# Feed-forward hidden blocks turned to channel-major by 32x32 Vector transposes and SBUF-to-SBUF DMAs instead of TensorE transposes

A Trainium2 kernel in Tile, reviewed for correctness before it was run.

## The reference

~~~python
import math
import jax
import jax.numpy as jnp
from jax import lax
import numpy as np
D_MODEL = 2048
BATCH = 1
SEQ = 256
DEPTH = 2
MEM_LEN = 256
CHUNK = 64
CONV_K = 4
NORM_EPS = 1e-6
L2_EPS = 1e-6
N_EVEN = (DEPTH + 1) // 2
N_ODD = DEPTH // 2
A_HEADS = 8
A_DK = 128
A_DV = D_MODEL // 2 // A_HEADS
A_QK = A_HEADS * A_DK
A_V = A_HEADS * A_DV
B_HEADS = 8
B_DK = 128
B_DV = D_MODEL // 2 // B_HEADS
B_QK = B_HEADS * B_DK
B_V = B_HEADS * B_DV
HY_SIZES = (A_QK, A_QK, A_V, A_V, B_QK, B_QK, B_V, B_V, B_HEADS, B_HEADS)
HY_PROJ = sum(HY_SIZES)
HY_MIX = A_V + B_V
SSD_DINNER = 2 * D_MODEL
SSD_HEADDIM = 64
SSD_HEADS = SSD_DINNER // SSD_HEADDIM
SSD_GROUPS = 8
SSD_DSTATE = 128
SSD_CONV_DIM = SSD_DINNER + 2 * SSD_GROUPS * SSD_DSTATE
SSD_PROJ = SSD_DINNER + SSD_CONV_DIM + SSD_HEADS
XA_HEADS = 4
XA_HEAD_DIM = 128
XA_DIM = XA_HEADS * XA_HEAD_DIM
D_FF = ((8 * D_MODEL + 3 * 256 - 1) // (3 * 256)) * 256
kernel_name = 'hybrid_hgrn2_gdn_ssd_trunk'
def _split(t, sizes):
    idx = [int(s) for s in np.cumsum(sizes)[:-1]]
    return jnp.split(t, idx, axis=-1)
def rmsnorm(x, w):
    xf = x.astype(jnp.float32)
    y = xf * lax.rsqrt(jnp.mean(xf * xf, axis=-1, keepdims=True) + NORM_EPS)
    return (y * w.astype(jnp.float32)).astype(x.dtype)
def heads(t, n):
    return t.reshape(t.shape[0], t.shape[1], n, -1)
def l2norm(t):
    return t * lax.rsqrt(jnp.sum(t * t, axis=-1, keepdims=True) + L2_EPS)
def gated_head_norm(o, w, gate):
    y = o * lax.rsqrt(jnp.mean(o * o, axis=-1, keepdims=True) + NORM_EPS)
    y = y.reshape(o.shape[0], o.shape[1], -1)
    return y * w.astype(jnp.float32) * jax.nn.silu(gate)
def causal_depthwise_conv(x, w):
    k_len, ch = w.shape
    return lax.conv_general_dilated(
        x, w.astype(x.dtype)[:, None, :], window_strides=(1,), padding=[(k_len - 1, 0)],
        dimension_numbers=('NWC', 'WIO', 'NWC'), feature_group_count=ch)
def _to_chunks(t):
    b, s, h, d = t.shape
    return t.reshape(b, s // CHUNK, CHUNK, h, d).transpose(1, 0, 3, 2, 4)
def _to_chunks_scalar(t):
    b, s, h = t.shape
    return t.reshape(b, s // CHUNK, CHUNK, h).transpose(1, 0, 3, 2)
def _from_chunks(t):
    nc, b, h, c, d = t.shape
    return t.transpose(1, 0, 3, 2, 4).reshape(b, nc * c, h, d)
def hgrn2_chunked(q, k, v, log_f):
    bsz, _, nh, dk = q.shape
    dv = v.shape[-1]
    qc, kc, vc = _to_chunks(q), _to_chunks(k), _to_chunks(v)
    gcum = jnp.cumsum(_to_chunks(log_f), axis=3)
    causal = jnp.tril(jnp.ones((CHUNK, CHUNK), bool))
    def step(state, inp):
        q_, k_, v_, g_ = inp
        diff = g_[:, :, :, None, :] - g_[:, :, None, :, :]
        decay = jnp.exp(jnp.where(causal[:, :, None], diff, -jnp.inf))
        attn = jnp.einsum('bhik,bhjk,bhijk->bhij', q_, k_, decay)
        o = jnp.einsum('bhij,bhjv->bhiv', attn, v_) + \
            jnp.einsum('bhik,bhkv->bhiv', q_ * jnp.exp(g_), state)
        g_last = g_[:, :, -1:, :]
        state = state * jnp.exp(g_last[:, :, 0, :])[..., None] + \
            jnp.einsum('bhjk,bhjv->bhkv', k_ * jnp.exp(g_last - g_), v_)
        return state, o
    s0 = jnp.zeros((bsz, nh, dk, dv), jnp.float32)
    _, o = lax.scan(step, s0, (qc, kc, vc, gcum))
    return _from_chunks(o)
def gated_delta_chunked(q, k, v, beta, g):
    bsz, _, nh, dk = q.shape
    dv = v.shape[-1]
    qc, kc, vc = _to_chunks(q), _to_chunks(k), _to_chunks(v)
    bc = _to_chunks_scalar(beta)
    gam = jnp.cumsum(_to_chunks_scalar(g), axis=-1)
    lower = jnp.tril(jnp.ones((CHUNK, CHUNK), bool))
    strict = jnp.tril(jnp.ones((CHUNK, CHUNK), jnp.float32), -1)
    decay = jnp.exp(jnp.where(lower, gam[..., :, None] - gam[..., None, :], -jnp.inf))
    kb = kc * bc[..., None]
    a_mat = jnp.einsum('zbhik,zbhjk->zbhij', kb, kc) * decay * strict
    eye = jnp.eye(CHUNK, dtype=jnp.float32)
    t_mat = lax.linalg.triangular_solve(eye + a_mat, jnp.broadcast_to(eye, a_mat.shape),
                                        left_side=True, lower=True, unit_diagonal=True)
    w = jnp.einsum('zbhij,zbhjk->zbhik', t_mat, kb * jnp.exp(gam)[..., None])
    u = jnp.einsum('zbhij,zbhjv->zbhiv', t_mat, vc * bc[..., None])
    qk = jnp.einsum('zbhik,zbhjk->zbhij', qc, kc) * decay
    q_dec = qc * jnp.exp(gam)[..., None]
    g_last = gam[..., -1]
    k_dec = kc * jnp.exp(g_last[..., None] - gam)[..., None]
    def step(state, inp):
        w_, u_, qk_, qd_, kd_, gl_ = inp
        v_new = u_ - jnp.einsum('bhck,bhkv->bhcv', w_, state)
        o = jnp.einsum('bhck,bhkv->bhcv', qd_, state) + jnp.einsum('bhij,bhjv->bhiv', qk_, v_new)
        state = state * jnp.exp(gl_)[..., None, None] + jnp.einsum('bhck,bhcv->bhkv', kd_, v_new)
        return state, o
    s0 = jnp.zeros((bsz, nh, dk, dv), jnp.float32)
    _, o = lax.scan(step, s0, (w, u, qk, q_dec, k_dec, g_last))
    return _from_chunks(o)
def ssd_chunked(x, dt, a_neg, b_in, c_in):
    bsz, seq, nh, hp = x.shape
    ng, ns = b_in.shape[2], b_in.shape[3]
    nr = nh // ng
    nc = seq // CHUNK
    xc = (x * dt[..., None]).reshape(bsz, nc, CHUNK, ng, nr, hp).transpose(1, 0, 2, 3, 4, 5)
    ac = (dt * a_neg).reshape(bsz, nc, CHUNK, ng, nr).transpose(1, 0, 3, 4, 2)
    bc = b_in.reshape(bsz, nc, CHUNK, ng, ns).transpose(1, 0, 2, 3, 4)
    cc = c_in.reshape(bsz, nc, CHUNK, ng, ns).transpose(1, 0, 2, 3, 4)
    acum = jnp.cumsum(ac, axis=-1)
    lower = jnp.tril(jnp.ones((CHUNK, CHUNK), bool))
    lmat = jnp.exp(jnp.where(lower, acum[..., :, None] - acum[..., None, :], -jnp.inf))
    cb = jnp.einsum('zbign,zbjgn->zbgij', cc, bc)
    y_diag = jnp.einsum('zbgrij,zbjgrp->zbigrp', cb[:, :, :, None] * lmat, xc)
    decay_states = jnp.exp(acum[..., -1:] - acum).transpose(0, 1, 4, 2, 3)
    chunk_states = jnp.einsum('zbjgn,zbjgrp->zbgrpn', bc, xc * decay_states[..., None])
    chunk_decay = jnp.exp(acum[..., -1])
    def step(h, inp):
        st, dec = inp
        return h * dec[..., None, None] + st, h
    h0 = jnp.zeros((bsz, ng, nr, hp, ns), jnp.float32)
    _, h_prev = lax.scan(step, h0, (chunk_states, chunk_decay))
    y_off = jnp.einsum('zbign,zbgrpn->zbigrp', cc, h_prev) * \
        jnp.exp(acum).transpose(0, 1, 4, 2, 3)[..., None]
    y = (y_diag + y_off).transpose(1, 0, 2, 3, 4, 5)
    return y.reshape(bsz, seq, nh, hp)
def hgrn2_gdn_mixer(u, w_in, lb, hgrn_norm, gdn_conv_w, gdn_a_log, gdn_dt_bias, gdn_norm, w_out):
    proj = jnp.matmul(u, w_in).astype(jnp.float32)
    a_q, a_f, a_i, a_g, b_q, b_k, b_v, b_g, b_beta, b_a = _split(proj, HY_SIZES)
    lb = lb.astype(jnp.float32)
    log_f = jnp.log(lb + (1.0 - lb) * jax.nn.sigmoid(a_f))
    k_a = (1.0 - lb) * jax.nn.sigmoid(-a_f)
    o_a = hgrn2_chunked(heads(jax.nn.silu(a_q), A_HEADS), heads(k_a, A_HEADS),
                        heads(a_i, A_HEADS), heads(log_f, A_HEADS))
    o_a = gated_head_norm(o_a, hgrn_norm, a_g)
    qkv = jax.nn.silu(causal_depthwise_conv(jnp.concatenate([b_q, b_k, b_v], axis=-1), gdn_conv_w))
    q_b, k_b, v_b = _split(qkv, (B_QK, B_QK, B_V))
    q_b = l2norm(heads(q_b, B_HEADS)) * (B_DK ** -0.5)
    k_b = l2norm(heads(k_b, B_HEADS))
    beta = jax.nn.sigmoid(b_beta)
    g = -jnp.exp(gdn_a_log.astype(jnp.float32)) * jax.nn.softplus(b_a + gdn_dt_bias.astype(jnp.float32))
    o_b = gated_delta_chunked(q_b, k_b, heads(v_b, B_HEADS), beta, g)
    o_b = gated_head_norm(o_b, gdn_norm, b_g)
    return jnp.matmul(jnp.concatenate([o_a, o_b], axis=-1), w_out.astype(jnp.float32))
def mamba2_mixer(u, w_in, conv_w, conv_b, dt_bias, a_log, d_skip, norm_w, w_out):
    proj = jnp.matmul(u, w_in).astype(jnp.float32)
    z, xbc, dt_raw = _split(proj, (SSD_DINNER, SSD_CONV_DIM, SSD_HEADS))
    xbc = jax.nn.silu(causal_depthwise_conv(xbc, conv_w) + conv_b.astype(jnp.float32))
    xs, b_in, c_in = _split(xbc, (SSD_DINNER, SSD_GROUPS * SSD_DSTATE, SSD_GROUPS * SSD_DSTATE))
    bsz, seq, _ = u.shape
    dt = jax.nn.softplus(dt_raw + dt_bias.astype(jnp.float32))
    a_neg = -jnp.exp(a_log.astype(jnp.float32))
    xh = xs.reshape(bsz, seq, SSD_HEADS, SSD_HEADDIM)
    y = ssd_chunked(xh, dt, a_neg,
                    b_in.reshape(bsz, seq, SSD_GROUPS, SSD_DSTATE),
                    c_in.reshape(bsz, seq, SSD_GROUPS, SSD_DSTATE))
    y = (y + d_skip.astype(jnp.float32)[:, None] * xh).reshape(bsz, seq, SSD_DINNER)
    y = rmsnorm(y * jax.nn.silu(z), norm_w)
    return jnp.matmul(y, w_out.astype(jnp.float32))
def memory_cross_attention(h, m, wq, wk, wv, wo):
    bsz, seq, _ = h.shape
    q = jnp.matmul(h, wq).reshape(bsz, seq, XA_HEADS, XA_HEAD_DIM)
    k = jnp.matmul(m, wk).reshape(bsz, m.shape[1], XA_HEADS, XA_HEAD_DIM)
    v = jnp.matmul(m, wv).reshape(bsz, m.shape[1], XA_HEADS, XA_HEAD_DIM)
    s = jnp.einsum('bshd,bmhd->bhsm', q.astype(jnp.float32), k.astype(jnp.float32)) * (XA_HEAD_DIM ** -0.5)
    p = jax.nn.softmax(s, axis=-1)
    o = jnp.einsum('bhsm,bmhd->bshd', p, v.astype(jnp.float32)).reshape(bsz, seq, XA_DIM)
    return jnp.matmul(o, wo.astype(jnp.float32))
def swiglu(h, w_gate, w_up, w_down):
    return jnp.matmul(jax.nn.silu(jnp.matmul(h, w_gate)) * jnp.matmul(h, w_up), w_down)
def _normal(key, shape, scale):
    return scale * jax.random.normal(key, shape, jnp.float32)
def _dense(key, shape):
    return _normal(key, shape, shape[-2] ** -0.5)
def _gain(key, shape):
    return 1.0 + _normal(key, shape, 0.02)
def _dt_bias(key, shape):
    dt = jnp.exp(jax.random.uniform(key, shape, jnp.float32, math.log(1e-3), math.log(1e-1)))
    return dt + jnp.log(-jnp.expm1(-dt))
def _a_log(key, shape):
    return jnp.log(jax.random.uniform(key, shape, jnp.float32, 1.0, 16.0))
def setup_inputs(seed: int = 0) -> dict:
    key = jax.random.key(seed)
    ks = jax.random.split(key, 32)
    return {
        'x': _normal(ks[0], (BATCH, SEQ, D_MODEL), 1.0),
        'mem': _normal(ks[1], (BATCH, MEM_LEN, D_MODEL), 1.0),
        'norm_mix': _gain(ks[2], (DEPTH, D_MODEL)),
        'norm_xattn': _gain(ks[3], (DEPTH, D_MODEL)),
        'norm_mem': _gain(ks[4], (DEPTH, D_MODEL)),
        'norm_ffn': _gain(ks[5], (DEPTH, D_MODEL)),
        'norm_final': _gain(ks[6], (D_MODEL,)),
        'hy_w_in': _dense(ks[7], (N_EVEN, D_MODEL, HY_PROJ)),
        'hgrn_lb_logits': _normal(ks[8], (N_EVEN + 1, A_QK), 0.1),
        'hgrn_norm': _gain(ks[9], (N_EVEN, A_V)),
        'gdn_conv_w': _normal(ks[10], (N_EVEN, CONV_K, B_QK + B_QK + B_V), CONV_K ** -0.5),
        'gdn_a_log': _a_log(ks[11], (N_EVEN, B_HEADS)),
        'gdn_dt_bias': _dt_bias(ks[12], (N_EVEN, B_HEADS)),
        'gdn_norm': _gain(ks[13], (N_EVEN, B_V)),
        'hy_w_out': _dense(ks[14], (N_EVEN, HY_MIX, D_MODEL)),
        'ssd_w_in': _dense(ks[15], (N_ODD, D_MODEL, SSD_PROJ)),
        'ssd_conv_w': _normal(ks[16], (N_ODD, CONV_K, SSD_CONV_DIM), CONV_K ** -0.5),
        'ssd_conv_b': _normal(ks[17], (N_ODD, SSD_CONV_DIM), 0.02),
        'ssd_dt_bias': _dt_bias(ks[18], (N_ODD, SSD_HEADS)),
        'ssd_a_log': _a_log(ks[19], (N_ODD, SSD_HEADS)),
        'ssd_d': 1.0 + _normal(ks[20], (N_ODD, SSD_HEADS), 0.1),
        'ssd_norm': _gain(ks[21], (N_ODD, SSD_DINNER)),
        'ssd_w_out': _dense(ks[22], (N_ODD, SSD_DINNER, D_MODEL)),
        'xa_wq': _dense(ks[23], (DEPTH, D_MODEL, XA_DIM)),
        'xa_wk': _dense(ks[24], (DEPTH, D_MODEL, XA_DIM)),
        'xa_wv': _dense(ks[25], (DEPTH, D_MODEL, XA_DIM)),
        'xa_wo': _dense(ks[26], (DEPTH, XA_DIM, D_MODEL)),
        'ffn_w_gate': _dense(ks[27], (DEPTH, D_MODEL, D_FF)),
        'ffn_w_up': _dense(ks[28], (DEPTH, D_MODEL, D_FF)),
        'ffn_w_down': _dense(ks[29], (DEPTH, D_FF, D_MODEL)),
    }
def reference(x, mem, norm_mix, norm_xattn, norm_mem, norm_ffn, norm_final,
              hy_w_in, hgrn_lb_logits, hgrn_norm, gdn_conv_w, gdn_a_log, gdn_dt_bias, gdn_norm, hy_w_out,
              ssd_w_in, ssd_conv_w, ssd_conv_b, ssd_dt_bias, ssd_a_log, ssd_d, ssd_norm, ssd_w_out,
              xa_wq, xa_wk, xa_wv, xa_wo, ffn_w_gate, ffn_w_up, ffn_w_down):
    lower_bounds = jnp.cumsum(jax.nn.softmax(hgrn_lb_logits.astype(jnp.float32), axis=0), axis=0)
    h = x
    for layer in range(DEPTH):
        u = rmsnorm(h, norm_mix[layer])
        if layer % 2 == 0:
            e = layer // 2
            mix = hgrn2_gdn_mixer(u, hy_w_in[e], lower_bounds[e], hgrn_norm[e], gdn_conv_w[e],
                                  gdn_a_log[e], gdn_dt_bias[e], gdn_norm[e], hy_w_out[e])
        else:
            o = layer // 2
            mix = mamba2_mixer(u, ssd_w_in[o], ssd_conv_w[o], ssd_conv_b[o], ssd_dt_bias[o],
                               ssd_a_log[o], ssd_d[o], ssd_norm[o], ssd_w_out[o])
        h = h + mix.astype(h.dtype)
        xa = memory_cross_attention(rmsnorm(h, norm_xattn[layer]), rmsnorm(mem, norm_mem[layer]),
                                    xa_wq[layer], xa_wk[layer], xa_wv[layer], xa_wo[layer])
        h = h + xa.astype(h.dtype)
        ff = swiglu(rmsnorm(h, norm_ffn[layer]), ffn_w_gate[layer], ffn_w_up[layer], ffn_w_down[layer])
        h = h + ff.astype(h.dtype)
    return rmsnorm(h, norm_final)
_drawn_inputs = setup_inputs
def setup_inputs(seed=0):
    import zlib
    import numpy as np
    out = dict(_drawn_inputs(seed))
    spreads = {}
    factors = {'norm_xattn': 8.0,
     'norm_mem': 8.0,
     'norm_ffn': 2.794,
     'norm_final': 2.785,
     'hgrn_lb_logits': 8.0,
     'hgrn_norm': 5.421,
     'gdn_norm': 5.556,
     'ssd_conv_b': 3.218,
     'ssd_norm': 4.342}
    for name, (base, spread) in spreads.items():
        noise = np.random.default_rng([zlib.crc32(name.encode()), seed]).standard_normal(out[name].shape)
        drawn = base * np.exp(spread * noise) if base else spread * noise
        out[name] = jnp.asarray(drawn.astype(out[name].dtype))
    for name, factor in factors.items():
        out[name] = (out[name] * factor).astype(out[name].dtype)
    return out
~~~

## The kernel before

This version passed the check below.

Parts that the change does not touch are left out, as marked.

~~~python
from contextlib import ExitStack
import numpy as np
import concourse.bass as bass
import concourse.tile as tile
from concourse import mybir
from concourse._compat import with_exitstack
F32 = mybir.dt.float32
F32R = mybir.dt.float32r
U32 = mybir.dt.uint32
I32 = mybir.dt.int32
AF = mybir.ActivationFunctionType
ALU = mybir.AluOpType
AX = mybir.AxisListType
PSUM = bass.MemoryType.PSUM
P = 128
D = 2048
T = 256
KT = D // P
DFF = 5632
EPS = 1e-6
COLS = {}
_n = 0
# ... lines 23 to 28 left out
NCOLS = _n
C_ID, C_GT, C_LE = 0, 128, 256
C_SUM, C_REST, C_HALF = 384, 512, 640
C_LV = 768
LEVELS = (1, 2, 4, 8, 16, 32, 64)
BLOCKS = {
# ... lines 35 to 46 left out
FIRST = {}
# ... lines 48 to 52 left out
BUFS = {"b2": 4, "tmp": 2, "sm": 2}
NCST = C_LV + 128 * len(LEVELS)
# ... lines 55 to 63 left out
def trunk(ctx: ExitStack, tc: tile.TileContext, A: dict, out: bass.AP):
    nc = tc.nc
    pe, act, dve, pool = nc.tensor, nc.scalar, nc.vector, nc.gpsimd
    cp = ctx.enter_context(tc.tile_pool(name="const", bufs=1))
    wp = ctx.enter_context(tc.tile_pool(name="w", bufs=4))
    up = ctx.enter_context(tc.tile_pool(name="u", bufs=16))
    mp = ctx.enter_context(tc.tile_pool(name="m", bufs=1))
    dp = ctx.enter_context(tc.tile_pool(name="d", bufs=1, space=bass.MemoryType.DRAM))
    pa = ctx.enter_context(tc.tile_pool(name="pa", bufs=4, space=PSUM))
    pt = ctx.enter_context(tc.tile_pool(name="pt", bufs=1, space=PSUM))
    pm = ctx.enter_context(tc.tile_pool(name="pm", bufs=3, space=PSUM))
    cols = cp.tile([P, NCOLS], F32, name="cols")
    nc.scalar.dma_start(cols[:, 0:KT], A["cols"][:, 0:KT])
    warm = cp.tile([P, 1], F32, name="warm")
    pool.memset(warm, 1.0)
    act.activation(warm, warm, AF.Square)
    cst = cp.tile([P, C_LV], F32, name="cst")
    ident = cst[:, C_ID:C_ID + P]
    le = cst[:, C_LE:C_LE + P]
    eps = cp.tile([P, 1], F32, name="eps")
    pool.memset(eps, EPS)
    gt, csum, rest, half = (cst[:, c:c + P] for c in (C_GT, C_SUM, C_REST, C_HALF))
    ones = cp.tile([P, 1], F32, name="ones")
# ... lines 87 to 89 left out
    def constants_in():
        later(nc.sync.dma_start(cst[:, 0:C_SUM], A["cst"][:, 0:C_SUM]))
        nc.gpsimd.dma_start(cst[:, C_SUM:], A["cst"][:, C_SUM:C_LV])
        later(nc.sync.dma_start(cols[:, KT:], A["cols"][:, KT:]))
    def col(name, i=0, n=1):
        o = COLS[name][0] + i
# ... lines 96 to 102 left out
    def t4(tag, shape, dt=F32):
        return mp.tile(shape, dt, name=tag, tag=tag, bufs=BUFS.get(tag, 1))
    def psb(shape=None):
        return pm.tile(shape or [P, 512], F32, name="mx", tag="mx")
    def log_exp_tables():
        tc.keep_in_program_order(act.preload_act_table_set("natural_log_exp_and_others"))
    def rsqrt(o, x, n, eps=EPS):
        shape = list(o.shape)
        tag = "b2" if shape[-1] > 8 else "sm"
        v, w = t4(tag, shape), t4(tag, shape)
        if isinstance(eps, float):
            dve.tensor_scalar(v, x, 1.0 / n, eps, op0=ALU.mult, op1=ALU.add)
        else:
            stt(v, x, 1.0 / n, eps, ALU.mult, ALU.add)
        dve.tensor_scalar(o.bitcast(I32), v.bitcast(I32), -0.5, float(0x5F3759DF), op0=ALU.mult, op1=ALU.add)
        for _ in range(3):
            tt(dve, w, o, o, ALU.mult)
            stt(w, w, -0.5, v, ALU.mult, ALU.mult)
            stt(o, w, 1.5, o, ALU.add, ALU.mult)
    def split(hi, lo, src):
        act.copy(hi, src)
        tt(dve, lo, src, hi.bitcast(F32), ALU.subtract)
    def wtiles(W, k0, nk, n0, n):
        step = 1024 // n
        name, layer = W
        t = FIRST[name, k0, n0, n]
        for kg in range(0, nk, step):
            raw = wp.tile([P, step, n], F32, name="wr", tag="wr", bufs=4)
            nc.sync.dma_start(raw, A[name][layer, t + kg // step].rearrange("p (k n) -> p k n", n=n))
            wh = wp.tile([P, step, n], F32R, name="wh", tag="wh")
            wl = wp.tile([P, step, n], F32R, name="wl", tag="wl")
            split(wh, wl, raw)
            for kk in range(step):
                yield kg + kk, wh[:, kk, :], wl[:, kk, :]
    def wstat(W, n0, u):
        acc = pa.tile([P, T], F32, name="acc", tag="acc")
        raw = wp.tile([P, KT, 64], F32, name="wr", tag="wr", bufs=4)
        nc.sync.dma_start(raw, A[W[0]][W[1], FIRST[W[0], 0, n0, 64]].rearrange("p (k n) -> p k n", n=64))
        for k in range(KT):
            if k % 8 == 0:
                w = wp.tile([P, 8, 2, 64], F32R, name="wh", tag="wh")
                split(w[:, :, 0], w[:, :, 1], raw[:, k:k + 8])
            for i, x in enumerate(u[k // 4]):
                mm(acc, w[:, k % 8].rearrange("p a n -> p (a n)"), x[:, k % 4, :], k == 0 and i == 0,
                   k == KT - 1 and i == 1)
        return acc
    stream, waiting = [], []
    def later_in_stream(ins, n):
        waiting.append((len(stream) + n - 1, ins))
    def xstat(W, n0, n, u, *rows):
        accs = [pa.tile([P, n], F32, name="acc", tag="acc") for _ in range(2)]
        rows = rows or ((0, KT),)
        nk = sum(r[1] for r in rows)
        tiles = (t[1:] for r in rows for t in wtiles(W, *r, n0, n))
        for k, (wh, wl) in enumerate(tiles):
            for a in range(2):
                xh = u[k // 4][0][:, k % 4, a * P:(a + 1) * P]
                xl = u[k // 4][1][:, k % 4, a * P:(a + 1) * P]
                mm(accs[a], xh, wh, k == 0, False)
                mm(accs[a], xh, wl, False, False)
                stream.append(mm(accs[a], xl, wh, False, k == nk - 1))
                for at, ins in waiting:
                    if at == len(stream) - 1:
                        behind(ins, stream[-1])
        return accs
    def utiles():
        return (up.tile([P, 4, T], F32R, name="u", tag="u"), up.tile([P, 4, T], F32R, name="u", tag="u"))
    class Lazy(list):
        def __init__(self, make):
            super().__init__()
            self.make = make
        def __getitem__(self, i):
            while len(self) <= i:
                self.make(len(self))
            return super().__getitem__(i)
    class SquareSum:
        def __init__(self):
            self.s = cp.tile([P, T], F32, name="ss", tag="ss", bufs=2)
            self.first = True
        def add(self, src):
            for i in range(2):
                q = t4("b2", [P, 2, T])
                act.activation(q, src[:, 2 * i:2 * i + 2], AF.Square)
                if self.first:
                    tt(dve, self.s, q[:, 0], q[:, 1], ALU.add)
                    self.first = False
                else:
                    tt(dve, q[:, 0], q[:, 0], q[:, 1], ALU.add)
                    tt(dve, self.s, self.s, q[:, 0], ALU.add)
        def column(self, n):
            r = cp.tile([P, 2], F32, name="r", tag="r", bufs=2)
            ps = psb([P, 2])
            for a in range(2):
                mm(ps[:, a:a + 1], self.s[:, a * P:(a + 1) * P], ones)
            rsqrt(r, ps, n)
            return r
    class Norm:
        def __init__(self, gain, load, r):
            self.gain = gain
            self.load = load
            self.u = Lazy(self.block)
            self.r = r
        def block(self, nb):
            src = self.load(nb)
            hi, lo = utiles()
            for c in range(4):
                g = col(self.gain[0], self.gain[1] + nb * 4 + c)
                act.activation(hi[:, c], src[:, c], AF.Copy, scale=g)
                stt(lo[:, c], src[:, c], g, hi[:, c].bitcast(F32), ALU.mult, ALU.subtract)
            self.u.append((hi, lo))
        def column(self):
            if callable(self.r):
                self.r = self.r()
            return self.r
    h = [cp.tile([P, 2, 512], F32, name=f"h{nb}") for nb in range(4)]
    def turned(src, i, ps=None, late=0):
        if ps is None:
            ps = psb([P, 2, T])
        for x in range(2):
            c = 2 * i + x
            for a in range(2):
                ins = pe.transpose(ps[:, x, a * P:(a + 1) * P], src[a][:, c * P:(c + 1) * P], ident)
                if late:
                    later_in_stream(ins, late)
        return ps
    class RowNorm:
        def __init__(self, gain):
            self.gain = gain
            self.u = []
            self.ss = cp.tile([P, 2, 4], F32, name="rss", tag="rss", bufs=2)
            self.r = None
        def block(self, nb, src, late=0):
            op = utiles()
            hi, lo = op
            for i in range(2):
                ps = turned((src[:, 0], src[:, 1]), i, None, late)
                for x in range(2):
                    c = 2 * i + x
                    g = col(self.gain[0], self.gain[1] + nb * 4 + c)
                    act.activation(hi[:, c], ps[:, x], AF.Copy, scale=g)
                    stt(lo[:, c], ps[:, x], g, hi[:, c].bitcast(F32), ALU.mult, ALU.subtract)
            self.u.append(op)
            self.squares(nb, src)
        def squares(self, nb, src):
            for a in range(2):
                act.activation(t4("b2", [P, 512]), src[:, a], AF.Square, accum_out=self.ss[:, a, nb:nb + 1])
        def column(self):
            if self.r is None:
                self.r = cp.tile([P, 2], F32, name="r", tag="r", bufs=2)
                s = t4("sm", [P, 2])
                dve.tensor_reduce(s, self.ss, axis=AX.X, op=ALU.add)
                rsqrt(self.r, s, D)
            return self.r
    def blk(W, nb):
        return W[nb * 512:(nb + 1) * 512, :].rearrange("(k p) t -> p k t", p=P)
    def behind(ins, other):
        tc.add_manual_dep(getattr(ins, "ins", ins), getattr(other, "ins", other).name, mybir.DependencyInfo(
            mybir.DependencyClass.NoSync, mybir.DependencyReason.DATA), reason="order")
    def project(W, u, rows, done=None, parts=None):
        for nb in range(3 if parts else 4):
            for a, acc in enumerate(xstat(W, nb * 512, 512, u, *rows)):
                hb = h[nb][:, a]
                tt(dve, hb, hb, acc, ALU.add)
                if parts:
                    parts(nb, a, 0, 512)
            if done:
                done(nb)
    def project_by_token(W, u, k0, nk, parts, done):
        t = FIRST[W[0], k0, 3 * 512, 512]
        w = []
        for i in range(nk // 2):
            raw = wp.tile([P, 2, 512], F32, name="wr", tag="wr", bufs=4)
            nc.sync.dma_start(raw, A[W[0]][W[1], t + i].rearrange("p (k n) -> p k n", n=512))
            if i < 2:
                wh, wl = (t4(tag, [P, 2, 512], F32R) for tag in (("X", "cv"), ("tmp", "tmp"))[i])
            else:
                wh, wl = (wp.tile([P, 2, 512], F32R, name=tag, tag=tag) for tag in ("wh", "wl"))
            split(wh, wl, raw)
            w.append((wh, wl))
        for a, c, n in ((0, 0, 512), (1, 0, 256), (1, 256, 256)):
            acc = pa.tile([P, n], F32, name="acc", tag="acc")
            for k in range(nk):
                wh, wl = (x[:, k % 2, c:c + n] for x in w[k // 2])
                xh, xl = (x[:, k % 4, a * P:(a + 1) * P] for x in u[k // 4])
                mm(acc, xh, wh, k == 0, False)
                mm(acc, xh, wl, False, False)
                mm(acc, xl, wh, False, k == nk - 1)
            hb = h[3][:, a, c:c + n]
            tt(dve, hb, hb, acc, ALU.add)
            parts(3, a, c, n)
            if c + n == 512:
                done(a)
    def softplus(o, x, shape):
        e = t4("b2", shape)
        w = t4("b2", shape)
        c = t4("b2", shape)
        act.activation(e, x, AF.Abs)
        act.activation(e, e, AF.Exp, scale=-1.0)
        dve.tensor_scalar(w, e, 1.0, None, op0=ALU.add)
        dve.tensor_scalar(c, w, -1.0, None, op0=ALU.add)
        tt(dve, c, e, c, ALU.subtract)
        act.activation(w, w, AF.Ln)
        act.activation(e, w, AF.Exp, scale=-1.0)
        tt(dve, c, c, e, ALU.mult)
        tt(dve, c, c, w, ALU.add)
        stt(o, x, 0.0, c, ALU.max, ALU.add)
    def conv(c, x, w):
        act.activation(c, x, AF.Copy, scale=w[:, 3:4])
        for s in range(1, 4):
            stt(c[:, s:T], x[:, 0:T - s], w[:, 3 - s:4 - s], c[:, s:T], ALU.mult, ALU.add)
    def evict(o, accs, r, func):
        with tc.high_priority():
            for a in range(2):
                act.activation(o[a], accs[a], func, scale=r[:, a:a + 1])
                if func == AF.Sigmoid:
                    stt(o[a], accs[a], r[:, a:a + 1], o[a], ALU.mult, ALU.mult)
    def rows(N, W, n0, func=AF.Copy, first=None):
        accs = xstat(W, n0, 512, N.u)
        if first:
            first()
        r = N.column()
        o = t4("raw", [P, 2, 512])
        o = [o[:, 0], o[:, 1]]
        evict(o, accs, r, func)
        return o
    def columns(N, W, n0, func=AF.Copy, first=None, late=0):
        o = rows(N, W, n0, func, first)
        for i in range(2):
            yield i, turned(o, i, pt.tile([P, 2, T], F32, name="tn", tag="tn"), late)
    def heads_by_token(N, W, n0, c0):
        s = t4("w", [P, T])
        act.copy(s, wstat(W, n0, N.u))
        ps = psb([P, 2, P])
        for a in range(2):
            pe.transpose(ps[:, a], s[:, a * P:(a + 1) * P], ident)
        o = t4("b2", [P, 2, 64 - c0])
# ... lines 339 to 341 left out
    def decays(gs, h0, pool_e):
        gs, gr = gs
        R, E = t4("tmp", [P, 4, 2, P]), t4(pool_e, [P, 4, 3, P])
        nc.gpsimd.dma_start(R, gr[h0:h0 + 4].partition_broadcast(P))
        s = gs[:, :, h0:h0 + 4].rearrange("p c m -> p m c")
        by64 = lambda x, c: x.rearrange("p m a (c i) -> p m (a c) i", i=64) if c == 4 else \
            x.rearrange("p m (c i) -> p m c i", i=64)
        tt(dve, by64(E[:, :, 0:2], 4), by64(R, 4), s[:, :, 0:4].unsqueeze(3).to_broadcast([P, 4, 4, 64]), ALU.add)
# ... lines 350 to 353 left out
    def decay_parts(gT, n):
        gr, gd = t4("b2", [n, 2, P]), dp.tile([n, 2, P], F32, name=f"rows{n}")
# ... lines 356 to 373 left out
    def head_norm(o_ps, gate, yT, eps):
        ms = cp.tile([P, 2, 4], F32, name="hms", tag="hms", bufs=1)
# ... lines 376 to 388 left out
    def head_out(yT, norm, g, home=None):
        hi, lo = home or utiles()
        for m in range(4):
            w = col(norm, g * 4 + m)
            ps = yT[m // 2][:, m % 2, :]
            act.activation(hi[:, m, :], ps, AF.Copy, scale=w)
            stt(lo[:, m, :], ps, w, hi[:, m, :].bitcast(F32), ALU.mult, ALU.subtract)
        return hi, lo
    def operand_home():
        o = up.tile([P, 2, 512], F32, name="uf", tag="u")
        pool.memset(o[:, 0, 0:1], 0.0)
        return o
    def gate_rows(N, W, n0, func=AF.Silu, tag="gate", n=512):
        o = t4(tag, [P, 2, 512]) if isinstance(tag, str) else tag
        for c in range(0, 512, n):
            accs = xstat(W, n0 + c, n, N.u)
            evict([o[:, a, c:c + n] for a in range(2)], accs, N.column(), func)
        return o
    def hybrid(N, nxt):
        W = ("hy_w_in", 0)
# ... lines 409 to 412 left out
        def small_heads():
# ... lines 414 to 416 left out
            na = cp.tile([P, 8], F32, name="na8")
# ... lines 418 to 424 left out
        def conv_in(j, g, o):
            for i, ps in columns(N, W, 4096 + 1024 * j + 512 * g, first=constants_in if (j, g) == (1, 0) else None,
                                 late=6 if (j, g) == (2, 1) else 0):
                for x in range(2):
                    m = 2 * i + x
                    conv(o[:, m, :], ps[:, x], col("gdn_conv", 4 * (8 * j + 4 * g + m), 4))
        d_m, d_x = [dp.tile([8, P + 1, P], F32, name=f"scratch{i}", tag=f"scratch{i}") for i in range(2)]
# ... lines 432 to 436 left out
        def levels_in():
            later(nc.sync.dma_start(lv[:, 0:len(LEVELS)], A["cst"][:, C_LV:NCST].rearrange("p (l n) -> p l n", n=P)))
            zero = t4("b2", [P, 4, P])
            pool.memset(zero, 0.0)
# ... lines 441 to 443 left out
        def gdn(g):
            kq = t4("kq", [P, 4, 2, T])
            nps = psb([P, 2, 2, 4])
            E = None
            for j, dst in ((1, 0), (0, 1)):
# ... lines 449 to 452 left out
                elif not j:
                    E = decays(heads[0], 4 * g, "D")
# ... lines 455 to 481 left out
            M = t4("MD", [P, 4, 3, P])
            for m in range(4):
# ... lines 484 to 486 left out
                mm(p1, kq[:, m, 0, P:T], kq[:, m, :, P:T])
                b0, b1 = rk[:, 0, m:m + 1], rk[:, 1, m:m + 1]
                stt(M[:, m, 0:2], p0[:, 0], b0, E[:, m, 0:2], ALU.mult, ALU.mult)
                stt(M[:, m, 2], p1[:, 0], b1, E[:, m, 2], ALU.mult, ALU.mult)
                stt(E[:, m, 0:2], p0[:, 1], b0, E[:, m, 0:2], ALU.mult, ALU.mult)
                stt(E[:, m, 2], p1[:, 1], b1, E[:, m, 2], ALU.mult, ALU.mult)
            for a in range(2):
                nc.gpsimd.dma_start(square(d_m, a), M[:, :, 2 * a, :])
            U = t4("b2", [64, 16, 16])
# ... lines 496 to 506 left out
            X = t4("X", [P, 2, 4, P])
            XT = t4("XT", [P, 2, 4, P])
# ... lines 509 to 512 left out
            for a in range(2):
                dve.transpose(flat(XT[:, a]), flat(X[:, a]))
            for li, s in enumerate(LEVELS):
                if s < 16:
                    continue
                mb = lv[:, li, :].unsqueeze(1).to_broadcast([P, 4, P])
                for a in range(2):
                    B = t4("b2", [P, 4, P])
                    tt(dve, B, M[:, :, 2 * a, :], mb, ALU.mult)
                    ps = psb([P, 4, P])
                    for m in range(4):
                        ins = mm(ps[:, m], B[:, m], XT[:, a, m])
                        if (s, a, m) == (16, 0, 0):
                            inverse.append(ins)
                    R = t4("b2", [P, 4, P])
# ... lines 528 to 532 left out
                    if s == 16:
                        dve.transpose(flat(XT[:, a]), flat(X[:, a]))
                    elif s == 32:
                        for b in (0, 64):
                            dve.transpose(XT[b + 32:b + 64, a, :, b:b + 32], X[b:b + 32, a, :, b + 32:b + 64])
            w = t4("w", [P, 2, 4, P])
            ps = psb([P, 4, P])
# ... lines 540 to 561 left out
        def hgrn(g):
# ... lines 563 to 574 left out
            for i, ps in columns(N, W, 512 * g, AF.Sigmoid):
                act.copy(kq[:, 1, 2 * i:2 * i + 2], ps)
            gate = gate_rows(N, W, 3072 + 512 * g, AF.Sigmoid, "gate" if g else homes[0])
            G = t4("cv", [P, 4, T])
            for m in range(4):
# ... lines 580 to 586 left out
            S = t4("D", [P, 12, P])
# ... lines 588 to 594 left out
            for li, s in enumerate(LEVELS):
# ... lines 596 to 601 left out
                if s < 64:
                    tt(dve, Xv[:, :, 1, :], Gv[:, :, 1, :], ref, ALU.subtract)
                    act.activation(Xl, Xl, AF.Exp)
                else:
                    act.activation(Xv[:, :, 0, :], Xv[:, :, 0, :], AF.Exp)
                    act.activation(Xv[:, :, 1, :], Gv[:, :, 1, :], AF.Exp)
# ... lines 608 to 622 left out
            tt(dve, G4[:, :, :, 1, :], G4[:, :, :, 1, :], G4[:, :, :, 0, 63:64].to_broadcast([P, 4, 2, 64]), ALU.add)
            tt(dve, Xl[:, :, 0:P], G[:, :, P - 1:P].to_broadcast([P, 4, P]), G[:, :, 0:P], ALU.subtract)
            act.activation(Xl[:, :, 0:P], Xl[:, :, 0:P], AF.Exp)
            act.activation(Xl[:, :, P:T], G[:, :, P:T], AF.Exp)
            tt(dve, Xl[:, :, 0:P], Xl[:, :, 0:P], k[:, :, 0:P], ALU.mult)
            tt(dve, Xl[:, :, P:T], Xl[:, :, P:T], q[:, :, P:T], ALU.mult)
            ps = psb([P, 4, P])
            for m in range(4):
                mm(ps[:, m], Xl[:, m, 0:P], Xl[:, m, P:T])
            act.copy(S[:, 8:12], ps)
            v = gate_rows(N, W, 2048 + 512 * g, AF.Copy, "vt" if g else homes[1]).rearrange("p a (m d) -> p a m d", m=4)
            return finish(g, v, gate, lambda m: S[:, 2 * m], lambda m: S[:, 8 + m], lambda m: S[:, 2 * m + 1],
                          "hgrn_norm", EPS, home)
        yb = [gdn(0)]
        homes = [operand_home(), operand_home()]
        at = len(stream)
        yb.append(gdn(1))
        behind(inverse[0], stream[at + 84])
        lg = col("lb", 0, 16)
        mx = cp.tile([P, 8], F32, name="lbm")
        e2 = cp.tile([P, 2, 8], F32, name="lbe")
        lb = cp.tile([P, 2, 8], F32, name="lbs")
        tt(dve, mx, lg[:, 0:8], lg[:, 8:16], ALU.max)
        tt(dve, e2, lg.rearrange("p (r c) -> p r c", r=2), mx.unsqueeze(1).to_broadcast([P, 2, 8]), ALU.subtract)
        act.activation(e2, e2, AF.Exp)
        tt(dve, mx, e2[:, 0], e2[:, 1], ALU.add)
        dve.reciprocal(mx, mx)
        tt(dve, lb[:, 0], e2[:, 0], mx, ALU.mult)
        dve.tensor_scalar(lb[:, 1], lb[:, 0], -1.0, 1.0, op0=ALU.mult, op1=ALU.add)
        Wo = ("hy_w_out", 0)
        ya = [hgrn(0)]
        at = len(stream)
        project(Wo, yb[:1], ((8, 4),))
        behind(inverse[1], stream[at + 15])
        memory_r()
        ya.append(hgrn(1))
        project(Wo, yb[1:] + ya[:1], ((12, 4), (0, 4)))
        at = len(stream)
        keys = memory_keys(0)
        behind(turns[-1], stream[at + 7])
        project(Wo, ya[1:], ((4, 4),), lambda nb: nxt.block(nb, h[nb], 5))
        return keys
    mem_r = []
    def memory_r():
        ss = cp.tile([P, 2, 4], F32, name="rss", tag="rss", bufs=2)
        mem_r.append(cp.tile([P, 2], F32, name="mem_r"))
        for nb in range(4):
            for a in range(2):
                t = t4("b2", [P, 512])
                nc.gpsimd.dma_start(t, A["mem"][a * P:(a + 1) * P, nb * 512:(nb + 1) * 512])
                act.activation(t, t, AF.Square, accum_out=ss[:, a, nb:nb + 1])
        s = t4("sm", [P, 2])
        dve.tensor_reduce(s, ss, axis=AX.X, op=ALU.add)
        rsqrt(mem_r[0], s, D)
    def memory_keys(layer):
        def load_mem(nb):
            raw = wp.tile([P, 4, T], F32, name="wr", tag="wr", bufs=4)
            nc.sync.dma_start(raw, blk(A["memT"], nb))
            return raw
        M = Norm(("norm_mem", 16 * layer), load_mem, mem_r[0])
        k = t4("X", [P, 4, T])
        for i, ps in columns(M, ("xa_wk", layer), 0):
            act.copy(k[:, 2 * i:2 * i + 2], ps)
        return M, k
    def xattn(layer, N, nxt, keys=None):
        q = t4("cv", [P, 4, T])
        for i, ps in columns(N, ("xa_wq", layer), 0):
            act.copy(q[:, 2 * i:2 * i + 2], ps)
        M, k = keys or memory_keys(layer)
        pT = [t4(tg, [P, 4, T]) for tg in ("D", "MD")]
        pr = t4("kq", [P, 2, 4, T])
        sc = float(P) ** -0.5
        sm = cp.tile([P, 2, 4], F32, name="xsm", tag="xsm")
        mx = cp.tile([P, 2, 4], F32, name="xmx", tag="xmx")
        for a in range(2):
            for i in range(2):
                ps = psb([P, 2, T])
                for x in range(2):
                    m = 2 * i + x
                    mm(ps[:, x], q[:, m, a * P:(a + 1) * P], k[:, m])
                mi = mx[:, a, 2 * i:2 * i + 2]
                dve.tensor_reduce(mi, ps, axis=AX.X, op=ALU.max)
                dve.tensor_scalar(mi, mi, -sc, None, op0=ALU.mult)
                for x in range(2):
                    m = 2 * i + x
                    act.activation(pr[:, a, m], ps[:, x], AF.Exp, bias=mx[:, a, m:m + 1], scale=sc,
                                   accum_out=sm[:, a, m:m + 1])
        for a in range(2):
            dve.reciprocal(sm[:, a], sm[:, a])
            tt(dve, pr[:, a], pr[:, a], sm[:, a].unsqueeze(2).to_broadcast([P, 4, T]), ALU.mult)
            for b in range(2):
                ps = psb([P, 4, P])
                for m in range(4):
                    pe.transpose(ps[:, m], pr[:, a, m, b * P:(b + 1) * P], ident)
                (act.copy if b else dve.tensor_copy)(pT[b][:, :, a * P:(a + 1) * P], ps)
        v = gate_rows(M, ("xa_wv", layer), 0, AF.Copy, "XT")
        hi, lo = utiles()
        for i in range(2):
            ps = psb([P, 2, T])
            for x in range(2):
                m = 2 * i + x
                for b in range(2):
                    mm(ps[:, x], v[:, b, m * P:(m + 1) * P], pT[b][:, m], x == 0 and b == 0, b == 1)
            split(hi[:, 2 * i:2 * i + 2], lo[:, 2 * i:2 * i + 2], ps)
        project(("xa_wo", layer), [(hi, lo)], ((0, 4),), lambda nb: nxt.block(nb, h[nb]))
    def ffn(layer, N, done=None, parts=None, by_token=None):
        b0 = 0
        for nblk in (4, 4, 3):
            hid = []
            late = None
            def turn(sg):
                hi, lo = op = utiles()
                for i in range(2):
                    split(hi[:, 2 * i:2 * i + 2], lo[:, 2 * i:2 * i + 2], turned(sg, i))
                hid.append(op)
            for b in range(b0, b0 + nblk):
                ga = xstat(("ffn_w_gate", layer), 512 * b, 512, N.u)
                r = N.column()
                sg = t4(("gate", "raw", "w")[b % 3], [P, 2, 512])
                sg = (sg[:, 0], sg[:, 1])
                for a in range(2):
                    act.activation(sg[a], ga[a], AF.Silu, scale=r[:, a:a + 1])
                if late:
                    turn(late)
                ua = xstat(("ffn_w_up", layer), 512 * b, 512, N.u)
                for a in range(2):
                    stt(sg[a], ua[a], r[:, a:a + 1], sg[a], ALU.mult, ALU.mult)
                late = sg
            turn(late)
            last = b0 + nblk == 11
            project(("ffn_w_down", layer), hid, ((4 * b0, 4 * nblk),), done if last else None, parts if last else None)
            if last and by_token:
                project_by_token(("ffn_w_down", layer), hid, 4 * b0, 4 * nblk, parts, by_token)
            b0 += nblk
    def ssd(N, nxt):
        W = ("ssd_w_in", 0)
        dt = t4("dt", [P, 2, 64])
        def step_sizes():
            ps = heads_by_token(N, W, 10240, 0)
            r = N.column()
            gT = t4("gT", [P, 2, 64])
            na = t4("na64", [P, 64])
            act.activation(na, col("ssd_a_log", 0, 64), AF.Exp)
            for a in range(2):
                stt(dt[:, a], ps[:, a], r[:, a:a + 1], col("ssd_dt_bias", 0, 64), ALU.mult, ALU.add)
            softplus(dt, dt, [P, 2, 64])
            stt(gT, dt, -1.0, na.unsqueeze(1).to_broadcast([P, 2, 64]), ALU.mult, ALU.mult)
            return decay_parts(gT, 64)
        gs = step_sizes()
        ssa = SquareSum()
        def bc(half):
            t = [t4(tag, [P, 4, T]) for tag in ("vt", "gate")]
            for j in range(2):
                for i, ps in columns(N, W, 8192 + 1024 * j + 512 * half):
                    for x in (2 * i, 2 * i + 1):
                        b = 32 + 8 * j + 4 * half + x
                        conv(t[j][:, x], ps[:, x % 2], col("ssd_conv", 4 * b, 4))
                        act.activation(t[j][:, x], t[j][:, x], AF.Silu, bias=col("ssd_conv_b", b))
            return t
        def group(g, bct):
            Bt, Ct = bct[0][:, g % 4, :], bct[1][:, g % 4, :]
            cb = t4("b2", [P, 3, P])
            p0 = psb([P, 2, P])
            mm(p0, Bt[:, 0:P], Ct)
            p1 = psb([P, P])
            mm(p1, Bt[:, P:T], Ct[:, P:T])
            tt(dve, cb[:, 0], p0[:, 0], le, ALU.mult)
            act.copy(cb[:, 1], p0[:, 1])
            tt(dve, cb[:, 2], p1, le, ALU.mult)
            xc = t4("cv", [P, 4, T])
            for i, px in columns(N, W, 4096 + 512 * g):
                for m in (2 * i, 2 * i + 1):
                    conv(xc[:, m], px[:, m % 2], col("ssd_conv", 4 * (4 * g + m), 4))
                    act.activation(xc[:, m], xc[:, m], AF.Silu, bias=col("ssd_conv_b", 4 * g + m))
            xd = t4("w", [P, 2, 8, 64])
            for a in range(2):
                ps = psb([P, 8, 64])
                for m in range(4):
                    pe.transpose(ps[:, 2 * m:2 * m + 2, :].rearrange("p a b -> p (a b)"),
                                 xc[:, m, a * P:(a + 1) * P], ident)
                tt(dve, xd[:, a], ps, dt[:, a, 8 * g:8 * g + 8].unsqueeze(2).to_broadcast([P, 8, 64]), ALU.mult)
            y = t4("X", [P, 4, T])
            for half in range(2):
                E = decays(gs, 8 * g + 4 * half, ("D", "MD")[half])
                tt(dve, E, E, cb.unsqueeze(1).to_broadcast([P, 4, 3, P]), ALU.mult)
                ps = psb([P, 2, T])
                for x in range(2):
                    for q in range(2):
                        for m in (2 * x, 2 * x + 1):
                            hd, o = 4 * half + m, ps[64 * (m % 2):64 * (m % 2) + 64, x, :]
                            if q:
                                mm(o[:, P:T], xd[:, 1, hd], E[:, m, 2], False, True)
                            else:
                                mm(o, xd[:, 0, hd], E[:, m, 0:2].rearrange("p a b -> p (a b)"), x == 0, False)
                for x in range(2):
                    m = 2 * half + x
                    stt(y[:, m], xc[:, m], col("ssd_d", 4 * g + m), ps[:, x], ALU.mult, ALU.add)
            for i, z in columns(N, W, 512 * g, AF.Silu):
                tt(dve, y[:, 2 * i:2 * i + 2], y[:, 2 * i:2 * i + 2], z, ALU.mult)
            hi, lo = utiles()
            for m in range(4):
                w = col("ssd_norm", 4 * g + m)
                act.activation(hi[:, m], y[:, m], AF.Copy, scale=w)
                stt(lo[:, m], y[:, m], w, hi[:, m].bitcast(F32), ALU.mult, ALU.subtract)
            ssa.add(y)
            return hi, lo
        Wo = ("ssd_w_out", 0)
        ys = []
        bct = bc(0)
        for g in range(4):
            ys.append(group(g, bct))
        kp = t4("kq", [P, 2, 2, 512])
        part = [t4("XT", [P, 2, 512]), t4("big", [P, 2, 512]), kp[:, 0], kp[:, 1]]
        for nb in range(4):
            accs = xstat(Wo, nb * 512, 512, ys)
            for a in range(2):
                act.copy(part[nb][:, a], accs[a])
        ys = []
        bct = bc(1)
        for g in range(4, 8):
            ys.append(group(g, bct))
        r = ssa.column(2 * D)
        for nb in range(4):
            accs = xstat(Wo, nb * 512, 512, ys, (KT, KT))
            for a in range(2):
                p, hb = part[nb][:, a], h[nb][:, a]
                tt(dve, p, p, accs[a], ALU.add)
                stt(hb, p, r[:, a:a + 1], hb, ALU.mult, ALU.add)
            nxt.block(nb, h[nb])
    def load_x(nb):
        raw = t4(("cv", "X", "XT", "MD")[nb], [P, 4, T])
        if nb == 0:
            nc.sync.dma_start(raw[:, 0:2], blk(A["xT"], nb)[:, 0:2])
            nc.scalar.dma_start(raw[:, 2:4], blk(A["xT"], nb)[:, 2:4])
        else:
            nc.sync.dma_start(raw, blk(A["xT"], nb))
        return raw
    def load_h():
        for nb in range(4):
            later(nc.sync.dma_start(h[nb], A["x"][:, nb * 512:(nb + 1) * 512].rearrange("(a p) c -> p a c", p=P)))
    def input_r():
        load_h()
        N = RowNorm(None)
# ... lines 866 to 879 left out
    xattn(1, N4, N5)
    gain = [t4(tg, [P, 2, 512]) for tg in ("XT", "vt")]
    for i in range(2):
        later(nc.sync.dma_start(gain[i], A["gain"][:, i * 1024:(i + 1) * 1024].rearrange("p (b c) -> p b c", b=2)))
    fs = cp.tile([P, 2, 4], F32, name="rss", tag="rss", bufs=2)
    fl = t4("sm", [P, 1])
    r = cp.tile([P, 2], F32, name="r", tag="r", bufs=2)
    def final(nb, a, c, n):
        hb = h[nb][:, a, c:c + n]
        if nb == 2 and a == 0:
            log_exp_tables()
        act.activation(t4("b2", [P, n]), hb, AF.Square, accum_out=fl if c else fs[:, a, nb:nb + 1])
        tt(dve, hb, hb, gain[nb // 2][:, nb % 2, c:c + n], ALU.mult)
    def store(a):
# ... lines 894 to 899 left out
        for nb in range(4):
            hb = h[nb][:, a]
            if nb == 1:
                act.activation(hb, hb, AF.Copy, scale=ra)
            else:
                dve.tensor_scalar(hb, hb, ra, None, op0=ALU.mult)
            nc.sync.dma_start(out[a * P:(a + 1) * P, nb * 512:(nb + 1) * 512], hb)
    ffn(1, N5, None, final, store)
def layout(inputs):
# ... lines 909 to 936 left out
def kernel(**inputs):
# ... lines 938 to 941 left out
    A = {n: nc.dram_tensor(f"in_{n}", a.shape, mybir.dt.from_np(a.dtype), kind="ExternalInput").ap()
         for n, a in arrays.items()}
    out = nc.dram_tensor("out", (T, D), F32, kind="ExternalOutput").ap()
# ... lines 945 to 949 left out
~~~

## The change

The SwiGLU product of each 512-wide hidden block is token-major and must become channel-major before the down projection. The change takes that turn off TensorE and PSUM for every block but the last of a group. VectorE transposes 32x32 squares into a staging tile, sixteen DMAs move the squares to their places in `lo`, and `split` then makes the high and low operands from `lo` in place. The last block of each group keeps the TensorE path because the down projection follows it at once.

~~~diff
--- before.py
+++ after.py
@@ -224,8 +224,17 @@
                 ins = pe.transpose(ps[:, x, a * P:(a + 1) * P], src[a][:, c * P:(c + 1) * P], ident)
                 if late:
                     later_in_stream(ins, late)
         return ps
+    def turned_by_dma(lo, src, tag):
+        t = t4(tag, [P, 2, 512])
+        for a in range(2):
+            dve.transpose(t[:, a], src[a])
+        z = lo.bitcast(F32).rearrange("p k (a q c) -> p k a q c", a=2, q=4)
+        y = t.rearrange("p a (k b c) -> p k a b c", k=4, b=4)
+        for q in range(4):
+            for b in range(4):
+                nc.sync.dma_start(z[32 * b:32 * b + 32, :, :, q, :], y[32 * q:32 * q + 32, :, :, b, :])
     class RowNorm:
         def __init__(self, gain):
             self.gain = gain
             self.u = []
@@ -729,12 +738,17 @@
         b0 = 0
         for nblk in (4, 4, 3):
             hid = []
             late = None
-            def turn(sg):
+            def turn(sg, b):
                 hi, lo = op = utiles()
-                for i in range(2):
-                    split(hi[:, 2 * i:2 * i + 2], lo[:, 2 * i:2 * i + 2], turned(sg, i))
+                if b < b0 + nblk - 1:
+                    turned_by_dma(lo, sg, ("X", "XT")[b % 2])
+                    for i in range(2):
+                        split(hi[:, 2 * i:2 * i + 2], lo[:, 2 * i:2 * i + 2], lo[:, 2 * i:2 * i + 2].bitcast(F32))
+                else:
+                    for i in range(2):
+                        split(hi[:, 2 * i:2 * i + 2], lo[:, 2 * i:2 * i + 2], turned(sg, i))
                 hid.append(op)
             for b in range(b0, b0 + nblk):
                 ga = xstat(("ffn_w_gate", layer), 512 * b, 512, N.u)
                 r = N.column()
@@ -742,14 +756,14 @@
                 sg = (sg[:, 0], sg[:, 1])
                 for a in range(2):
                     act.activation(sg[a], ga[a], AF.Silu, scale=r[:, a:a + 1])
                 if late:
-                    turn(late)
+                    turn(late, b - 1)
                 ua = xstat(("ffn_w_up", layer), 512 * b, 512, N.u)
                 for a in range(2):
                     stt(sg[a], ua[a], r[:, a:a + 1], sg[a], ALU.mult, ALU.mult)
                 late = sg
-            turn(late)
+            turn(late, b)
             last = b0 + nblk == 11
             project(("ffn_w_down", layer), hid, ((4 * b0, 4 * nblk),), done if last else None, parts if last else None)
             if last and by_token:
                 project_by_token(("ffn_w_down", layer), hid, 4 * b0, 4 * nblk, parts, by_token)
~~~

## The check

The check is the build for the chip, then a run in the instruction-level simulator with its race detector on. The run must end, and the outputs must be finite and agree with the reference within bounds. The ways it can end:

A. it passes
B. a data race: two accesses to the same memory (SBUF, PSUM or DRAM) that nothing orders, a PSUM bank conflict among them
C. a semaphore race: a wait that different increments can meet, or an increment or clear that is not ordered with a wait and can change what the wait sees
D. deadlock or hang: instructions wait on each other for ever, whether the build finds the cycle, the simulator stops, or the run times out
E. NaN or inf turns up in an output or on the way
F. wrong values: finite, but they differ from the reference by more than the check allows
G. a read of memory that was never written or still holds another tile's data, or an access out of bounds
H. the build refuses the kernel: no space, an operand or instruction that the hardware rules do not allow, or a check of the builder such as low-precision accumulation
I. the chip stops the program with an error

## The review, before the run

**Staging tiles, the riskiest part.** `turned_by_dma` allocates `t = t4(tag, [P, 2, 512])` with `tag` from `("X", "XT")[b % 2]`. `t4` uses `BUFS.get(tag, 1)`, and `BUFS` names only `b2`, `tmp` and `sm`. So "X" and "XT" have one slot each, and every other live user of those tags matters.

- Layer 0: `xattn` holds `k` in "X" and `v` in "XT". Both have had their last read before the feed-forward projections need the slots. The SSD's `y` and `part[0]` come later and are released before `xattn(1)`. This is safe.
- Layer 1, "X": `k` of `xattn(1)` is finished. `project_by_token` takes "X" for its first `wh`, after the last staging use. This is safe.
- Layer 1, "XT": between `xattn(1)` and `ffn(1, N5, None, final, store)` the code runs `gain = [t4(tg, [P, 2, 512]) for tg in ("XT", "vt")]` and fills both tiles by DMA. `gain[0]` therefore owns the only "XT" slot when `ffn(1)` begins. Its readers are in `final`: `tt(dve, hb, hb, gain[nb // 2][:, nb % 2, c:c + n], ALU.mult)` for nb 0 and 1. They run only in the third group, where `parts if last else None` is not None.

Tracing `ffn(1)`: the first group has b0=0 and nblk=4. At b=2 the code calls `turn(late, 1)`. Since 1 < 3, it takes the DMA path with tag "XT".

The first write of that tile is `dve.transpose(t[:, a], src[a])`. It needs the slot, so it waits for the release of `gain[0]`, which waits for every reader in `final`. Those readers need `h[0]` and `h[1]` after the last `project`.

That `project` adds to the same `h` tiles as the first group's, whose matmuls read `hid[1]`. `hid[1]` comes from the DMAs out of this very staging tile. The cycle closes: staging tile → `hid[1]` → `project` → `final` → release of `gain[0]` → staging tile.

Reordering cannot help, because first writes within one tag keep code order and the gain DMA is written first. The later odd blocks 5 and 9 would meet the same holder. Before the change, "XT" had no user inside `ffn`, so the parked gain was harmless.

**Index map.** After the block transpose, partition 32q+i and column 128k+32b+c hold token 32q+c and channel 128k+32b+i. The DMA puts this at `z[32b+i, k, a, q, c]`, which is channel 128k+32b+i and token 128a+32q+c. The sixteen (q, b) pairs cover `lo` exactly once. Correct.

**DMA shape.** The source has partition, k (step 128), a (step 512) and 32 contiguous elements, so four dimensions. Only dim 0 steps partitions, as the Trainium skill's SBUF page requires. No other visible DMA needs four dimensions after merging, so a builder limit is possible.

**In-place split.** `act.copy(hi, src)` reads `lo` as F32. The subtraction then writes `lo` over the same elements in the same order. Tile orders DMA → ACT → DVE on the tile. `lo` is fully written before it is read.

**F32R operand.** `lo` first receives F32 bits from a DMA, but the last writer before the matmul is the F32R subtract. The values equal those of the old path up to exact data movement.

**"u" slots.** Norm operands hold 8 tiles and four hidden blocks hold 8, which fits 16 as before. Only the first-write order within a pair changes.

**Sync queue.** In code order, the sixteen DMAs sit ahead of later weight loads. Apart from a "u" slot for `lo` and the previous DMA on each completion semaphore, they wait only for finished Vector work, so this delays but cannot block by itself.

**Closure values.** `turn(late, b)` after the loop sees the last b and takes the TensorE branch. Correct.

**PSUM.** Use of the `mx` tag only falls.

The place that deserves the least trust is the "XT" staging tag in `ffn(1)` while `gain[0]` is live.

Chances: A 4%, B 1%, C 1%, D 80%, E 1%, F 2%, G 1%, H 9%, I 1%.

Forecast: D.

## The result

The version deadlocked.

~~~text
DeadlockException: Deadlock detected!
Tile XT_18027 (needed by I-18028, InstStreamTranspose from kernel.py::231) is waiting for a slot of tag 'XT' (without tag= or offset=, a tile's tag is its name) of pool 'm' (bufs=1); all of that tag's slots are held by XT_17234.
Tile wh_18648 (needed by I-18650, InstTensorCopy from kernel.py::123) is waiting for a slot of tag 'wh' (without tag= or offset=, a tile's tag is its name) of pool 'w' (bufs=4); all of that tag's slots are held by wh_18576, wh_18594, wh_18612, wh_18630.
Tile wr_18722 (needed by I-18723, InstDMACopy from kernel.py::131) is waiting for a slot of tag 'wr' (without tag= or offset=, a tile's tag is its name) of pool 'w' (bufs=4); all of that tag's slots are held by wr_18646, wr_18664, wr_18686, wr_18704.
If the tiles on a line above must be live at the same time, raise bufs= for their tag or give some of them another tag.
  line 959, in kernel: with tile.TileContext(nc, schedule_with_timeline_sim=True) as tc:
~~~

## The repair

A later version passed the same check. Against the failing version:

~~~diff
--- before.py
+++ after.py
@@ -219,27 +219,29 @@
         if ps is None:
             ps = psb([P, 2, T])
         for x in range(2):
             c = 2 * i + x
             for a in range(2):
                 ins = pe.transpose(ps[:, x, a * P:(a + 1) * P], src[a][:, c * P:(c + 1) * P], ident)
                 if late:
                     later_in_stream(ins, late)
         return ps
-    def turned_by_dma(lo, src, tag):
-        t = t4(tag, [P, 2, 512])
+    def turned_by_dma(src, tags):
+        y = t4(tags[0], [P, 4, 4, 2, 32])
+        z = t4(tags[1], [P, 4, 8, 32])
         for a in range(2):
-            dve.transpose(t[:, a], src[a])
-        z = lo.bitcast(F32).rearrange("p k (a q c) -> p k a q c", a=2, q=4)
-        y = t.rearrange("p a (k b c) -> p k a b c", k=4, b=4)
+            dve.transpose(y[:, :, :, a, :].rearrange("p b k c -> p k b c"), src[a])
+        d = dp.tile([4, 32, 4, 256], F32, name="turns", tag="turns", bufs=2)
         for q in range(4):
-            for b in range(4):
-                nc.sync.dma_start(z[32 * b:32 * b + 32, :, :, q, :], y[32 * q:32 * q + 32, :, :, b, :])
+            nc.gpsimd.dma_start(d[:, :, q].rearrange("b r x -> r b x"),
+                                y[32 * q:32 * q + 32].rearrange("r b k a c -> r b (k a c)"))
+        nc.gpsimd.dma_start(z.rearrange("p q k c -> p (q k c)"), d.rearrange("b r q x -> (b r) (q x)"))
+        return z.rearrange("p q k c -> p k q c")
     class RowNorm:
         def __init__(self, gain):
             self.gain = gain
             self.u = []
             self.ss = cp.tile([P, 2, 4], F32, name="rss", tag="rss", bufs=2)
             self.r = None
         def block(self, nb, src, late=0):
             op = utiles()
             hi, lo = op
@@ -736,21 +738,22 @@
         project(("xa_wo", layer), [(hi, lo)], ((0, 4),), lambda nb: nxt.block(nb, h[nb]))
     def ffn(layer, N, done=None, parts=None, by_token=None):
         b0 = 0
         for nblk in (4, 4, 3):
             hid = []
             late = None
             def turn(sg, b):
                 hi, lo = op = utiles()
                 if b < b0 + nblk - 1:
-                    turned_by_dma(lo, sg, ("X", "XT")[b % 2])
+                    z = turned_by_dma(sg, (("X", "cv"), ("tmp", "tmp"))[b % 2])
                     for i in range(2):
-                        split(hi[:, 2 * i:2 * i + 2], lo[:, 2 * i:2 * i + 2], lo[:, 2 * i:2 * i + 2].bitcast(F32))
+                        o = [x[:, 2 * i:2 * i + 2].rearrange("p k (a q c) -> p (k a) q c", a=2, q=4) for x in op]
+                        split(*o, z[:, 4 * i:4 * i + 4])
                 else:
                     for i in range(2):
                         split(hi[:, 2 * i:2 * i + 2], lo[:, 2 * i:2 * i + 2], turned(sg, i))
                 hid.append(op)
             for b in range(b0, b0 + nblk):
                 ga = xstat(("ffn_w_gate", layer), 512 * b, 512, N.u)
                 r = N.column()
                 sg = t4(("gate", "raw", "w")[b % 3], [P, 2, 512])
                 sg = (sg[:, 0], sg[:, 1])
~~~

## Why

**The fault.** The change gives the staging tile of every odd block that it stages (1, 5 and 9) the tag "XT":

`turned_by_dma(lo, sg, ("X", "XT")[b % 2])`

`BUFS` does not list "XT", so `BUFS.get(tag, 1)` gives it one slot. In layer 1 that slot is already taken by a line outside the diff:

`gain = [t4(tg, [P, 2, 512]) for tg in ("XT", "vt")]`

**Code order.** `gain[0]` is created and loaded before `ffn(1, N5, None, final, store)`. The staging tile of block 1 comes later, at b=2, where `turn(late, b - 1)` runs. So the holder is `gain[0]` and the waiter is the first `dve.transpose(t[:, a], src[a])` of block 1.

The tile numbers agree. Tiles and instructions appear to share one counter (`XT_18027`, `I-18028`). The 792 numbers strictly between `XT_17234` and `XT_18027` can be counted:
- 6 for the other gain tile, the two gain DMAs, `fs`, `fl` and `r`;
- 730 for five `xstat` calls of 146 each;
- 25 for `turn` of block 0;
- 16 for the first `N.column()` (taking N5 as a `RowNorm`);
- 13 for three `sg` tiles, six activations and four multiplies;
- 2 for block 1's `utiles()`.

They sum to 792, so `XT_17234` is `gain[0]`. The count assumes `later`, whose body is left out, takes no number.

**The cycle.**
- The staging tile needs the slot of `gain[0]`.
- `gain[0]` is released after its readers in `final`, for nb 0 and 1. These run only in the third group, since `parts if last else None` withholds `final` before that.
- Those readers use `h[0]` and `h[1]`, to which the first group's `project` must already have added.
- That `project` multiplies by `hid[1]`, which is split from the data of the waiting staging tile.

**The other two lines follow from it.** Counting on from `XT_18027` puts the four held `wh` tiles at weight groups 2 to 5 of the first `project`, nb=0. Group 2 covers k = 4 and 5, which read `u[1]`, that is `hid[1]`. The split of group 6 therefore gets no `wh`. The four `wr` tiles of groups 6 and 7 and of nb=1's groups 0 and 1 then stay full, and the next load waits. More `wh` or `wr` slots would not break the cycle.

**The repair.** The line that cures it is

`z = turned_by_dma(sg, (("X", "cv"), ("tmp", "tmp"))[b % 2])`

No tile inside `ffn` takes "XT" any more, so `gain[0]` can keep its slot until `final`. "X" and "cv" were last used by the finished attention's `k` and `q`. "tmp" has two slots, enough for the pair an odd block needs. `project_by_token` uses the same tags, but only after the last staging. The dependency itself is removed, so this is a cure.

The repair also goes through the DRAM tile `d`, moves the DMAs to `nc.gpsimd`, cuts sixteen DMAs to five and splits from `z` instead of in place in `lo`. None of this bears on the cycle, except that the new route needs two staging tiles per turn and so two slots.

**Smallest change, not run:** keep the failing version and replace only ("X", "XT") with ("X", "tmp"). The other remedy that the tool names, a second "XT" slot, is also not run; it costs 4 KiB per partition, and the space left is not shown.

**Not settled:** whether the sixteen-DMA route would have passed the rest of the check, since the build stopped first.

## On a chip

This version never reaches a chip, because the build stops while it assigns slots. The conflict is more than a checker's objection: with one buffer under both uses, the staging transposes would overwrite the gains that `final` still has to read, and the final norm would come out wrong. This rests on the code and the tool message; nothing was run on a chip.

## The review in hindsight

The review was right on both letter and cause. The deciding step was to list the other users of the two staging tags layer by layer instead of stopping at the changed function. That led to "`gain[0]` therefore owns the only "XT" slot when `ffn(1)` begins", and then to the readers of `gain[0]` sitting behind `parts if last else None`. It followed the chain through `h` back to `hid[1]` and closed the cycle before forecasting.

One sentence is loose. On the sync queue it says the DMAs "wait only for finished Vector work". For block 1 of `ffn(1)` the Vector transposes never start, as the review's own cycle shows, so that work is not finished. The sentence did not affect the forecast.

## What to carry to other kernels

When a change takes a scratch tile from a tag with few slots, list every tile of that tag in the whole program, for each call of the function, including tiles that the caller fills early and reads late. For each holder, find its last reader and ask whether that reader depends on the new tile. A function called once per layer can be free of conflict in one call and deadlock in another. In a deadlock message with several waiting tags, look for the tile on which the others depend; where its cycle does not pass through the others' slots, more slots for them do not break it.
